# A change to a kernel

A Trainium2 kernel in Tile for eight cores. Each change is traced through the code before it is run; then its result is given, and at the end why.

## The inputs

From the reference program:

~~~python
D_MODEL = 1024
BATCH = 1
SEQ = 512
DEPTH = 1
CTX_LEN = 256
GRID_W = 64
GLA_HEADS = 4
GLA_DK = 128
GLA_DV = 256
GLA_RANK = 16
GLA_TAU = 16.0
GLA_CHUNK = 64
GLA_QK = GLA_HEADS * GLA_DK
GLA_V = GLA_HEADS * GLA_DV
RET_HEADS = 4
RET_DK = 128
RET_DV = 256
RET_CHUNK = 128
RET_QK = RET_HEADS * RET_DK
RET_V = RET_HEADS * RET_DV
ROPE_BASE = 10000.0
N_GROUPS = 4
EXPERTS_PER_GROUP = 8
N_EXPERTS = N_GROUPS * EXPERTS_PER_GROUP
TOP_K = 2
EXPERT_FF = 256
MOE_BLOCK = 128
NORM_EPS = 1e-6
IN_SPLITS = (GLA_QK, GLA_QK, GLA_V, GLA_V, GLA_RANK, GLA_RANK,
             RET_QK, RET_QK, RET_V, RET_V, D_MODEL, D_MODEL)
IN_WIDTH = sum(IN_SPLITS)
kernel_name = 'hybrid_gla_retention_hmoe_dit_block'
_drawn_inputs = setup_float32
def setup_float32(seed: int = 0) -> dict:
    key = jax.random.key(0)
    ks = jax.random.split(key, 24)
    def nrm(k, shape, scale):
        return jax.random.normal(k, shape, jnp.float32) * scale
    D = D_MODEL
    return {
        'x': nrm(ks[0], (BATCH, SEQ, D), 1.0),
        'c': nrm(ks[1], (BATCH, D), 1.0),
        'ctx': nrm(ks[2], (BATCH, CTX_LEN, D), 1.0),
        'c_ctx': nrm(ks[3], (D,), 1.0),
        'w_ada': nrm(ks[4], (DEPTH, D, 6 * D), D ** -0.5),
        'b_ada': nrm(ks[5], (DEPTH, 6 * D), 0.02),
        'norm_mix': 1.0 + nrm(ks[6], (DEPTH, D), 0.05),
        'norm_ffn': 1.0 + nrm(ks[7], (DEPTH, D), 0.05),
        'w_in': nrm(ks[8], (DEPTH, D, IN_WIDTH), D ** -0.5),
        'gla_lr_w': nrm(ks[9], (DEPTH, 2, GLA_RANK, GLA_QK), GLA_RANK ** -0.5),
        'gla_lr_b': nrm(ks[10], (DEPTH, 2, GLA_QK), 0.1),
        'gla_norm': 1.0 + nrm(ks[11], (DEPTH, GLA_DV), 0.05),
        'w_branch_gla': nrm(ks[12], (DEPTH, GLA_V, D), GLA_V ** -0.5),
        'w_branch_ret': nrm(ks[13], (DEPTH, RET_V, D), RET_V ** -0.5),
        'w_out': nrm(ks[14], (DEPTH, D, D), D ** -0.5),
        'w_router_group': nrm(ks[15], (DEPTH, D, N_GROUPS), D ** -0.5),
        'b_router_group': nrm(ks[16], (DEPTH, N_GROUPS), 0.01),
        'w_router_expert': nrm(ks[17], (DEPTH, D, N_EXPERTS), D ** -0.5),
        'b_router_expert': nrm(ks[18], (DEPTH, N_EXPERTS), 0.01),
        'w_expert_gate': nrm(ks[19], (DEPTH, N_EXPERTS, D, EXPERT_FF), D ** -0.5),
        'w_expert_up': nrm(ks[20], (DEPTH, N_EXPERTS, D, EXPERT_FF), D ** -0.5),
        'w_expert_down': nrm(ks[21], (DEPTH, N_EXPERTS, EXPERT_FF, D), EXPERT_FF ** -0.5),
        'norm_final': 1.0 + nrm(ks[22], (D,), 0.05),
    }
def setup_float32(seed=0):
    import zlib
    import numpy as np
    out = dict(_drawn_inputs(seed))
    spreads = {}
    factors = {'b_router_group': 5.789, 'b_router_expert': 2.854, 'gla_lr_b': 2.741}
    for name, (base, spread) in spreads.items():
        noise = np.random.default_rng([zlib.crc32(name.encode()), seed]).standard_normal(out[name].shape)
        drawn = base * np.exp(spread * noise) if base else spread * noise
        out[name] = __import__('jax').numpy.asarray(drawn.astype(out[name].dtype))
    for name, factor in factors.items():
        out[name] = (out[name] * factor).astype(out[name].dtype)
    return out
def setup_inputs():
    return {k: jnp.asarray(v).astype(jnp.bfloat16) for k, v in setup_float32(0).items()}
~~~

## The kernel

This version passes the check below. Parts that the changes do not touch are left out, as marked.

~~~python
import math
from contextlib import ExitStack
import ml_dtypes
import numpy as np
import concourse.bass as bass
from concourse import mybir
BF = mybir.dt.bfloat16
F32 = mybir.dt.float32
U16 = mybir.dt.uint16
I32 = mybir.dt.int32
F16 = mybir.dt.float16
ACT = mybir.ActivationFunctionType
ALU = mybir.AluOpType
AX = mybir.AxisListType
GROUPS = [list(range(8))]
EPS = 1e-6
WN = 128
PK = 256
def input_shard_spec():
    return {}
def _tables():
    p = np.arange(128)
    f = np.zeros((128, 320), np.float32)
    f[:, 0:128] = np.eye(128)
    same = (p[:, None] // 64 == p[None, :] // 64) & (p[:, None] % 32 == p[None, :] % 32)
# ... lines 26 to 34 left out
            perm[m - 32, m] = 1.0
    b[:, 128:256] = perm
    b[:, 256:384] = p[:, None] < p[None, :]
    b[:, 384:512] = p[None, :] < p[:, None]
    for m in range(128):
        b[m // 32 % 2, 1156 + m] = 1.0
        b[2 + m // 32 % 2, 1284 + m] = 1.0
    b[0:32, 512:640] = p[0:32, None] == p[None, :] % 32
    for v in range(4):
        for m in range(128):
            o = 4 * v + 2 * (m // 32 % 2)
            b[o:o + 2, 640 + v * 128 + m] = 1.0
    for c in range(4):
        b[4 + 2 * c:6 + 2 * c, 1152 + c] = 1.0
    rope = np.zeros((2, 128, 2, 512), np.float32)
    rope[0, :, 0, :] = 1.0
    t = np.arange(512)
    inv = 10000.0 ** (-np.arange(32, dtype=np.float32) / 32)
    for m in range(128):
        pos = (t // 64) if m < 64 else (t % 64)
        ang = pos.astype(np.float32) * inv[m % 32]
        rope[1, m, 0, :] = np.cos(ang)
        rope[1, m, 1, :] = np.sin(ang)
    core = np.zeros((8, 128, 4), np.float32)
    for r in range(8):
        h = r % 4
        if r < 4:
            core[r, :, 0] = 1.0
        else:
            core[r, :, 1] = 1.0
            for d, base in enumerate((-5.0, -5.5)):
                lg = math.log1p(-(2.0 ** (base - h))) * 16.0
                core[r, :, 2 + d] = lg - math.log(-math.expm1(lg))
    io = np.zeros((128, 516), np.float16)
    io[:, 0:512] = np.arange(1, 513)
    io[:, 512:516] = 1 + WN * np.arange(4)
    return f, b.astype(ml_dtypes.bfloat16), rope.astype(ml_dtypes.bfloat16), core, io
def kernel(tc, ins, outs):
    nc = tc.nc
    with ExitStack() as es:
        _body(tc, nc, ins, outs, es)
def _body(tc, nc, ins, outs, es):
    V, A, P, T, S = nc.vector, nc.scalar, nc.gpsimd, nc.tensor, nc.sync
    keep = es.enter_context(tc.sbuf_pool(name="keep", bufs=1))
    work = es.enter_context(tc.sbuf_pool(name="wk", bufs=2))
    psum = es.enter_context(tc.psum_pool(name="ps", bufs=1))
    cnt = [0]
    SHARE = {
        "x": "m8a", "wa2": "m8a", "weu1": "m8a",
        "hT": "m8b", "H2": "m8b", "R": "m8b", "wvg": "m8c", "wed0": "m8c",
        "oT0": "m8d", "xg": "m8d", "F": "m8d", "oT1": "m8e", "Gw": "m8e", "H2T": "m8d",
        "wo0": "m8f", "Y": "m8f", "wo1": "m8g", "part": "m8g",
        "xc": "m4a", "sgate": "m4a", "wa1": "m4b", "wm": "m4b", "th": "m4c", "St": "m4c",
        "w_k": "m2a", "hl": "m2a", "w_q": "m2b", "h2": "m2b", "rope": "m2c", "hf": "m2c", "vl": "m2d", "h2T": "m2d", "dg4": "m2d",
        "AT": "m1a", "h2b": "m1a", "lrl": "m1f", "a2h": "m2a", "of": "m1b", "pkc": "m1b", "dg2": "m1b", "shb": "m2c", "G": "m2d", "hid0": "kc0", "hid1": "kc1", "hid2": "first0", "Y3": "m2c", "St3": "m1f", "G3": "m1a", "lr512": "m1g", "osrc1": "m1g", "lr256": "m1h", "osrc2": "m1h", "oS1": "m1d", "nr4": "m1d", "dum": "m1c", "ysrc": "m1c",
    }
    WTAG = {"da": ("f512", 5), "dm": ("f512", 5), "xx": ("f512", 5), "r0": ("f512", 5), "ru": ("f512", 5), "a2": ("f512", 5),
            "nj": ("sqj", 2), "sqj": ("sqj", 2), "yg": ("f256", 3), "sil": ("f256", 3), "nb": ("f256", 3)}
    def sb(shape, dt=BF, name=None):
        cnt[0] += 1
        n = name or f"t{cnt[0]}"
        return keep.tile(shape, dt, name=n, tag=SHARE.get(n, n))
    kp = sb
    def wk(shape, dt=BF, tag="w"):
        cnt[0] += 1
        tg, bufs = WTAG.get(tag, (tag, 2))
        return work.tile(shape, dt, name=f"{tag}{cnt[0]}", tag=tg, bufs=bufs)
    def ps(shape, dt=F32, tag="ch"):
        cnt[0] += 1
        return psum.tile(shape, dt, name=f"ps{cnt[0]}", tag=tag, bufs={"ch": 4, "kq": 2, "pj": 2}[tag])
    SYNC = mybir.DependencyInfo(mybir.DependencyClass.Sync, mybir.DependencyReason.DATA)
    ORDER = mybir.DependencyInfo(mybir.DependencyClass.NoSync, mybir.DependencyReason.DATA)
    def after(inst, *deps, kind=SYNC):
        for d in deps:
            tc.add_manual_dep(inst.ins, d.ins.name, kind)
        return inst
    chain = []
    def load(out, in_, *deps, lag=4):
        d = S.dma_start(out=out, in_=in_)
        if len(chain) >= lag:
            after(d, chain[-lag])
        after(d, *deps)
        chain.append(d)
        if pend:
            after(S.dma_start(out=pend[0][0], in_=pend[0][1]), d, kind=ORDER)
            pend.pop(0)
        return d
    pend = []
    A.preload_act_table_set("natural_log_exp_and_others")
    tf, tb, trope, tcore, tio = _tables()
    d_io = nc.inline_tensor(tio, name="tab_io")
    d_f = nc.inline_tensor(tf, name="tab_f")
    d_b = nc.inline_tensor(tb, name="tab_b")
    d_rope = nc.inline_tensor(trope, name="tab_rope")
    d_core = nc.inline_tensor(tcore, name="tab_core")
    w_in = ins["w_in"][0]
    w_ada = ins["w_ada"][0]
    ct = sb([128, 2, 8], name="ct")
    A.dma_start(out=ct[:, 0], in_=ins["c"][0].rearrange("(p k) -> p k", k=8))
    A.dma_start(out=ct[:, 1], in_=ins["c_ctx"][:].rearrange("(p k) -> p k", k=8))
    cb = kp([128, 1412], name="cb")
    A.dma_start(out=cb[:, 0:128], in_=d_b[:, 0:128])
    ident = cb[:, 0:128]
    dum = kp([128, 512], name="dum")
    P.memset(dum[:], 0.0)
    def warm(n, *deps):
        p = ps([128, 512], tag="pj")
        for _ in range(n):
            after(T.matmul(p[:], lhsT=dum[:, 0:128], rhs=dum[:], start=True, stop=True), *deps, kind=ORDER)
    warm(11)
    pid = S.partition_id()
    typ = pid // 4
    hd = pid % 4
    wa1 = sb([128, 8, 256], name="wa1")
    S.dma_start(out=wa1[:], in_=w_ada[:, bass.ds(pid * 256, 256)].rearrange("(p k) c -> p k c", k=8))
    brow = sb([2, 128], name="brow")
    S.dma_start(out=brow[:], in_=ins["b_ada"][0, bass.ds(pid * 256, 256)].rearrange("(k p) -> k p", p=128))
    xc = sb([128, 2, 1024], name="xc")
    S.dma_start(out=xc[:], in_=ins["ctx"][0].rearrange("(t p) d -> p t d", p=128))
# ... lines 154 to 156 left out
    def xload(i, n=1):
        return S.dma_start(out=x[:, i:i + n], in_=ins["x"][0, i * 128:(i + n) * 128].rearrange("(t p) d -> p t d", p=128))
    xload(0)
    S.dma_start(out=vrow[8:10, :], in_=ins["gla_lr_b"][0, :, bass.ds(hd * 128, 128)])
    S.dma_start(out=vrow[10:12, :], in_=ins["gla_norm"][0].rearrange("(k p) -> k p", p=128))
    xload(1)
# ... lines 163 to 168 left out
    def rsqrt_a(out, in_, n, scale=1.0):
        t = wk([128, n], F32, tag=f"rs{n}")
        A.activation(out=t[:], in_=in_, func=ACT.Ln, bias=eps[:], scale=scale)
        return A.activation(out=out, in_=t[:], func=ACT.Exp, scale=-0.5)
    def rsqrt(out, in_, n, scale=None):
        t = wk([128, n], F32, tag=f"rs{n}")
        if scale is None:
            V.tensor_scalar(out=t[:], in0=in_, scalar1=EPS, scalar2=None, op0=ALU.add)
        else:
            V.tensor_scalar(out=t[:], in0=in_, scalar1=scale, scalar2=EPS, op0=ALU.mult, op1=ALU.add)
        P.tensor_tensor(out=out, in0=t[:], in1=mhalf[:, 0:n], op=ALU.pow)
    def exchange(dst, src, pat, kind, sizes=None):
        with tc.collective(replica_groups=GROUPS, shared_outs=[dst], sems=1) as cc:
            (recv,) = cc.sems
            n = cc.remote_dma_broadcast_einops(dst, src, remote_sem=recv, **{kind: pat}, **({"sizes": sizes} if sizes else {}))
            cc.wait_inc(recv, n, acquire=[dst])
# ... lines 185 to 187 left out
    V.tensor_scalar(out=ec[:], in0=ec[:], scalar1=1.0, scalar2=None, op0=ALU.add)
    V.reciprocal(ec[:], ec[:])
    scf = sb([128, 2, 8], F32, name="scf")
    V.tensor_tensor(out=scf[:].rearrange("p a b -> p (a b)"), in0=ec[:], in1=ctf, op=ALU.mult)
    sct = sb([128, 4, 8], name="sct")
    V.tensor_copy(sct[:, 0:2], scf[:])
    V.tensor_tensor(out=sct[:, 2:4], in0=scf[:], in1=sct[:, 0:2], op=ALU.subtract)
    pb = ps([128, 2], BF)
    T.transpose(pb[:], brow[:], ident[0:2, 0:2])
    bt = sb([128, 2], F32, name="bt")
    V.tensor_copy(bt[:], pb[:])
# ... lines 199 to 203 left out
    V.tensor_tensor(out=a1[:], in0=pa[:, :, 0:2], in1=bt[:].unsqueeze(2).to_broadcast([128, 2, 2]), op=ALU.add)
    a1i = V.tensor_tensor(out=a1[:], in0=pa[:, :, 2:4], in1=a1[:], op=ALU.add)
    a1g = sb([128, 8, 4], F32, name="a1g")
    warm(8, a1m)
    pv = ps([128, 12], BF)
    T.transpose(pv[:], vrow[:], ident[0:12, 0:12])
    vt = sb([128, 12], F32, name="vt")
    V.tensor_copy(vt[:], pv[:])
# ... lines 212 to 215 left out
    def small(out, in_, *deps):
        return after(S.dma_start(out=out, in_=in_), *(deps or (ami,)))
    chain.append(after(xload(2, 2), a1i))
    def wcols(off, n, dst):
        load(dst, w_in[:, bass.ds(off, n)].rearrange("(k p) c -> p k c", p=128), ami)
    wlr = sb([128, 8, 32], name="wlr")
    load(wlr[:], w_in[:, 3072:3104].rearrange("(k p) c -> p k c", p=128), ami)
# ... lines 223 to 225 left out
    P.memset(gw32[:], 0.0)
    small(core[:], d_core[bass.ds(pid, 1)].rearrange("o p f -> (o p) f"))
    for d in range(2):
        small(out=gw32[16 * d:16 * d + 16, d, :], in_=ins["gla_lr_w"][0, d, :, bass.ds(hd * 128, 128)])
    wvg = sb([128, 8, 512], name="wvg")
    wcols(1024 + pid * 256 + typ * 2080, 256, wvg[:, :, 0:256])
# ... lines 232 to 234 left out
    rope = sb([128, 2, 512], name="rope")
    load(rope[:], d_rope[bass.ds(typ, 1)].rearrange("o p a t -> (o p) a t"))
    wcols(2048 + pid * 256 + typ * 2080, 256, wvg[:, :, 256:512])
    def build_h(tiles, cc, hT, eng):
        nt = len(tiles)
        dg = sb([128, nt, 2, 128], name=f"dg{nt}")
        for t, xt in enumerate(tiles):
            ss = sb([128, 1], F32)
            jk = wk([128, 1024], BF, tag="sqj")
            if eng[t] == 0:
                A.activation(out=jk[:], in_=xt, func=ACT.Square, accum_out=ss[:])
# ... lines 246 to 250 left out
            rsqrt_a(rs[:], ss[:], 1, 1.0 / 1024)
            V.tensor_scalar(out=dg[:, t, 0], in0=ident, scalar1=rs[:], scalar2=None, op0=ALU.mult)
            V.scalar_tensor_tensor(out=dg[:, t, 1], in0=ident, scalar=rs[:], in1=dg[:, t, 0], op0=ALU.mult, op1=ALU.subtract)
        W = nt * 128
        for k in range(8):
            if nt == 2:
                if k % 2 == 0:
                    ptp = ps([128, 2, W], tag=("kq", "pj", "ch", "ch")[k // 2])
                pt = ptp[:, k % 2]
            else:
                pt = ps([128, W], tag=("kq", "pj", "ch", "ch")[k % 4])[:]
            for t, xt in enumerate(tiles):
                for v in range(2):
# ... lines 264 to 273 left out
    for j in range(2):
        load(wa2[:, 4 * j:4 * j + 4], w_ada[:, bass.ds(2048 + pid * 512, 512)].rearrange("(p k) c -> p k c", k=8)[:, 4 * j:4 * j + 4])
    def late_small(out, in_):
        pend.append((out, in_))
    ba2 = sb([2, 512], name="ba2")
    P.memset(ba2[:], 0.0)
    late_small(out=ba2[0:1], in_=ins["b_ada"][:, bass.ds(2048 + pid * 512, 512)])
    wm = sb([128, 2, 8, 128], name="wm")
    wcols(6176 + pid * 128, 128, wm[:, 0])
    wcols(7200 + pid * 128, 128, wm[:, 1])
    wb = kp([128, 16, 128], name="wb")
    for i, nm in enumerate(("w_branch_gla", "w_branch_ret")):
        load(wb[:, i * 8:i * 8 + 8, :], ins[nm][0, :, bass.ds(pid * 128, 128)].rearrange("(k p) c -> p k c", p=128))
    cf = kp([128, 320], F32, name="cf")
    load(cf[:], d_f[:, :])
    identf, fold, fold64 = cf[:, 0:128], cf[:, 128:256], cf[:, 256:320]
    xo = kp([128, 512], name="xo")
    for a in range(2):
        for h in range(2):
            late_small(out=xo[64 * a + 32 * h:64 * a + 32 * h + 32, :], in_=ins["x"][0, bass.ds(pid * 64 + 32 * a, 32), h * 512:h * 512 + 512])
    nr4 = kp([4, 512], name="nr4")
    late_small(out=nr4[0:2], in_=ins["norm_ffn"][0].rearrange("(h f) -> h f", h=2))
    late_small(out=nr4[2:4], in_=ins["norm_final"][:].rearrange("(h f) -> h f", h=2))
    nfr = kp([8, 128], name="nfr")
    late_small(out=nfr[:], in_=ins["norm_ffn"][0].rearrange("(k p) -> k p", p=128))
    io = kp([128, 516], F16, name="io")
    late_small(out=io[:], in_=d_io[:, :])
    wr = kp([128, 8, 36], name="wr")
    late_small(out=wr[:, :, 0:4], in_=ins["w_router_group"][0].rearrange("(k p) c -> p k c", p=128))
# ... lines 303 to 309 left out
    def expert_load(nm, dst, e):
        load(dst, ins[nm][0, bass.ds(pid + 8 * e, 1)].rearrange("o (k p) c -> p (o k) c", p=128))
    weg = sb([128, 4, 8, 256], name="weg")
    weu = [sb([128, 2, 8, 256], name="weu0"), None]
    wed = [None, sb([128, 2, 2, 1024], name="wed1")]
    for e in range(4):
        expert_load("w_expert_gate", weg[:, e], e)
    for e in range(2):
        expert_load("w_expert_up", weu[0][:, e], e)
    for e in range(2):
        expert_load("w_expert_down", wed[1][:, e], e + 2)
    pgw = ps([128, 2, 128])
    T.matmul(pgw[:].rearrange("p d c -> p (d c)"), lhsT=cb[0:32, 512:640], rhs=gw32[:].rearrange("p d c -> p (d c)"), start=True, stop=True)
    gwm = sb([128, 2, 128], name="gwm")
    V.tensor_scalar(out=gwm[:], in0=pgw[:], scalar1=isg, scalar2=None, op0=ALU.mult)
    bz = sb([128, 2], F32, name="bz")
    V.scalar_tensor_tensor(out=bz[:], in0=vt[:, 8:10], scalar=isg, in1=core[:, 2:4], op0=ALU.mult, op1=ALU.add)
    gn = sb([128, 2], F32, name="gn")
    V.tensor_scalar(out=gn[:], in0=vt[:, 10:12], scalar1=isg, scalar2=isr, op0=ALU.mult, op1=ALU.add)
    def projT(w, h, W, m=128, dep=None, tag="pj"):
        p = ps([m, W], tag=tag)
        for k in range(8):
            mm = T.matmul(p[:], lhsT=w[:, k, :], rhs=h[:, k, :], start=k == 0, stop=k == 7)
            if dep is not None:
                after(mm, dep, kind=ORDER)
        return p
    Eall = [sb([128, 6, 2], F32), sb([128, 6, 2], F32)]
    last_exp = []
    def low_rank(h, W):
        plr = ps([128, W], tag="pj")
        for k in range(2):
            for g in range(4):
                T.matmul(plr[32 * g:32 * g + 32, :], lhsT=wlr[:, 2 * g + k, :], rhs=h[:, 2 * g + k, :], start=k == 0, stop=k == 1)
        lr = sb([128, W], name=f"lr{W}")
        A.copy(lr[:], plr[:])
        return lr
    def decays(lr, W, need_q, at, d):
        n = W // 128
        out = []
        for d in (d,):
            pz = ps([128, W])
            T.matmul(pz[:], lhsT=gwm[:, d, :], rhs=lr[:], start=True, stop=True)
            a = wk([128, W], F32, tag="da")
            A.activation(out=a[:], in_=pz[:], func=ACT.Abs, bias=bz[:, d:d + 1])
# ... lines 354 to 358 left out
            P.memset(ce[:, 0:1], 0.0)
            V.tensor_tensor_scan(out=ce[:, 1:W + 1], data0=m[:], data1=a[:], initial=0.0, op0=ALU.add, op1=ALU.subtract)
            xx = wk([128, n, 128], F32, tag="xx")
            src = ce[:, 1:W + 1] if d == 0 else ce[:, 0:W]
            mid = ce[:, 0:W].rearrange("p (n c) -> p n c", c=128)[:, :, 64:65]
            (V if need_q else P).tensor_tensor(out=xx[:], in0=src.rearrange("p (n c) -> p n c", c=128), in1=mid.to_broadcast([128, n, 128]), op=ALU.subtract)
            V.tensor_scalar(out=xx[:], in0=xx[:], scalar1=1280.0, scalar2=-1280.0, op0=ALU.min, op1=ALU.max)
            sg = 1.0 if d == 0 else -1.0
# ... lines 367 to 373 left out
            df = sb([128, 2 * n], F32)
            V.tensor_tensor(out=df[:], in0=ce[:, 64:W + 1:64], in1=ce[:, 0:W:64], op=ALU.subtract)
            o = at[d]
            last_exp.append(A.activation(out=Eall[d][:, o:o + n].rearrange("p n c -> p (n c)"), in_=df[:], func=ACT.Exp, scale=1.0 / 16))
# ... lines 378 to 381 left out
    for d in range(2):
        dl.append(decays(lrl, 512, True, (2, 0), d))
        dc.append(decays(lrc, 256, False, (0, 4), d))
    def ktrans(kk, n, eng):
        p = ps([128, n, 128], BF)
        for i in range(n):
            T.transpose(p[:, i], kk[:, i * 128:i * 128 + 128], ident)
        t = sb([128, n, 128])
        if eng == 0:
            A.copy(t[:], p[:])
        else:
            V.tensor_copy(t[:], p[:])
        return t
    def rope_apply(w, scale):
        p = projT(w, hT, 512, tag="kq")
        t = wk([128, 512], BF, tag="rt")
        A.activation(out=t[:], in_=p[:], func=ACT.Copy)
        r0 = wk([128, 512], F32, tag="r0")
        V.scalar_tensor_tensor(out=r0[:], in0=p[:], scalar=scale, in1=rope[:, 0], op0=ALU.mult, op1=ALU.mult)
        pp = ps([128, 512])
        T.matmul(pp[:], lhsT=cb[:, 128:256], rhs=t[:], start=True, stop=True)
        u = wk([128, 512], F32, tag="ru")
        V.scalar_tensor_tensor(out=u[:], in0=pp[:], scalar=scale, in1=rope[:, 1], op0=ALU.mult, op1=ALU.mult)
# ... lines 405 to 410 left out
    for k in range(8):
        T.matmul(pa2[:], lhsT=sct[:, 0:3:2, k], rhs=wa2[:, k, :], start=k == 0, stop=False)
    T.matmul(pa2[:], lhsT=cb[0:2, 0:2], rhs=ba2[:], start=False, stop=True)
    a2h = wk([2, 1024], tag="sqj")
    A.copy(a2h[:, 0:512], pa2[:])
    V.tensor_tensor(out=a2h[:, 512:1024], in0=pa2[:], in1=a2h[:, 0:512], op=ALU.subtract)
    a2g = sb([16, 1024], name="a2g")
    exchange(a2g[:], a2h[:], "R p f -> S (R p) f", "repeat")
# ... lines 419 to 427 left out
        V.tensor_tensor(out=t[:], in0=pk[:], in1=dc[d]["ek"][:], op=ALU.mult)
        kc.append(t)
    vc = sb([128, 2, 256], name="vc")
    pvc = ps([128, 2, 256], tag="pj")
    for t in range(2):
        for k in range(8):
# ... lines 434 to 439 left out
        V.tensor_tensor(out=t[:], in0=kr[:], in1=dl[d]["ek"][:], op=ALU.mult)
# ... lines 441 to 448 left out
    for t in range(2):
        p = ps([128, 2, 256], tag="pj")
        for b in range(2):
            for k in range(8):
# ... lines 453 to 458 left out
        V.tensor_tensor(out=dd[:], in0=ef[:, 1:10:2], in1=ef[:, 2:12:2], op=ALU.mult)
# ... lines 460 to 462 left out
    for n in range(5):
        for d in range(2):
# ... lines 465 to 471 left out
            p = ps([128, 256])
            T.matmul(p[:], lhsT=kT[:, i], rhs=vv[:, i], start=True, stop=prev[d] is None)
            if prev[d] is not None:
                T.matmul(p[:], lhsT=ident, rhs=prev[d][:], start=False, stop=True)
            s = sb([128, 256], name="first0" if n == 0 and d == 0 else None)
            if d == 0:
# ... lines 478 to 484 left out
    for d in range(2):
        p = ps([128, 4, 128])
        for i in range(4):
            sl = slice(i * 128, i * 128 + 128)
            lastA = T.matmul(p[:, i], lhsT=kk[d][:, sl], rhs=qq[d][:, sl], start=True, stop=True)
        pA.append(p)
    AT = sb([128, 4, 128], name="AT")
# ... lines 492 to 495 left out
    for t in range(2):
        p = ps([128, 2, 256], tag="pj")
        for b in range(2):
            for k in range(8):
                T.matmul(p[:, b], lhsT=hT[:, k, (2 * t + b) * 128:(2 * t + b) * 128 + 128], rhs=wvg[:, k, 256:512], start=k == 0, stop=k == 7)
        last_gate.append(after(A.activation(out=sgate[:, 2 * t:2 * t + 2], in_=p[:], func=ACT.Silu), pre18, kind=ORDER))
    wed[0] = sb([128, 2, 2, 1024], name="wed0")
    for e in range(2):
        expert_load("w_expert_down", wed[0][:, e], e)
    oTt = [sb([128, 2, 8, 256], name=f"oT{i}") for i in range(2)]
    oT = [oTt[i // 2][:, i % 2] for i in range(4)]
# ... lines 507 to 512 left out
    for n, i in enumerate(order):
# ... lines 514 to 516 left out
        p = po[i] = pp2[:, n % 2]
        T.matmul(p, lhsT=AT[:, i], rhs=vl[:, i], start=True, stop=False)
        T.matmul(p, lhsT=qq[0][:, sl], rhs=Sin[0][i][:], start=False, stop=False)
        last_po = T.matmul(p, lhsT=qq[1][:, sl], rhs=Sin[1][i][:], start=False, stop=True)
        bs = wk([128, 6], F32, tag="st")
        V.bn_stats(out=bs[:], in_=p)
        V.bn_aggr(out=mv[:, i], in_=bs[:])
    e2 = sb([128, 4], F32, name="e2")
    V.scalar_tensor_tensor(out=e2[:], in0=mv[:, :, 0], scalar=isg, in1=mv[:, :, 0], op0=ALU.mult, op1=ALU.mult)
    V.scalar_tensor_tensor(out=e2[:], in0=e2[:], scalar=EPS, in1=mv[:, :, 1], op0=ALU.add, op1=ALU.add)
    mu = sb([128, 4], F32, name="mu")
    V.tensor_scalar(out=mu[:], in0=mv[:, :, 0], scalar1=isr, scalar2=-1.0, op0=ALU.mult, op1=ALU.mult)
# ... lines 529 to 531 left out
    V.tensor_tensor(out=nmu[:], in0=mu[:], in1=rso[:], op=ALU.mult)
    for n, i in enumerate(order):
# ... lines 534 to 536 left out
        else:
            A.activation(out=nb[:], in_=po[i], func=ACT.Identity, scale=rso[:, i:i + 1], bias=nmu[:, i:i + 1])
        on = wk([128, 256], BF, tag="on")
        V.tensor_tensor(out=on[:], in0=nb[:], in1=sgate[:, i], op=ALU.mult)
        pt = ps([128, 2, 128], BF)
        for b in range(2):
            T.transpose(pt[:, b], on[:, b * 128:b * 128 + 128], ident)
        o = sb([128, 2, 128], name=f"osrc{i}")
        last_o.append(A.activation(out=o[:, 0], in_=pt[:, 0], func=ACT.Copy, scale=gn[:, 0:1]))
        V.tensor_scalar(out=o[:, 1], in0=pt[:, 1], scalar1=gn[:, 1:2], scalar2=None, op0=ALU.mult)
# ... lines 547 to 550 left out
        last_gate.append(after(A.activation(out=th[:, b], in_=p[:], func=ACT.Tanh, scale=0.5), pre18, kind=ORDER))
    pre6 = after(A.preload_act_table_set("natural_log_exp_and_others"), *last_gate, *last_o, kind=ORDER)
    with tc.collective(replica_groups=GROUPS, shared_outs=[oT[i] for i in range(4)], sems=4) as cc:
        sems = list(cc.sems)
        ns = []
# ... lines 556 to 566 left out
        V.scalar_tensor_tensor(out=yg[:], in0=th[:, :, i * 128:i * 128 + 128], scalar=1.0, in1=p[:], op0=ALU.add, op1=ALU.mult)
        V.tensor_tensor(out=ysrc[:, i * 128:i * 128 + 128], in0=yg[:, 0], in1=yg[:, 1], op=ALU.add)
# ... lines 569 to 571 left out
    for v in range(2):
        p = ps([128, 512])
        T.matmul(p[:], lhsT=cb[0:4, 1156 + v * 128:1284 + v * 128], rhs=nr4[:], start=True, stop=True)
        A.copy(nf2[:, v], p[:])
    bc = kp([128, 4, 512], F32, name="bc")
    for v in range(4):
        p = ps([128, 512])
        sel = cb[0:16, 640 + v * 128:768 + v * 128]
        T.matmul(p[:], lhsT=sel, rhs=a2g[:, 0:512], start=True, stop=False)
        T.matmul(p[:], lhsT=sel, rhs=a2g[:, 512:1024], start=False, stop=True)
        if v == 2:
            V.scalar_tensor_tensor(out=bc[:, v], in0=p[:], scalar=1.0, in1=nf2[:, 0], op0=ALU.add, op1=ALU.mult)
# ... lines 584 to 593 left out
    C = kp([128, 17], name="C")
    P.memset(C[:, 0:1], 0.0)
    ones = kp([128, 128], name="ones")
    P.memset(ones[:], 1.0)
    pn = ps([128, 8], BF)
    T.transpose(pn[:], nfr[:], ident[0:8, 0:8])
    nfc = sb([128, 8], F32, name="nfc")
    V.tensor_copy(nfc[:], pn[:])
# ... lines 602 to 608 left out
    V.scalar_tensor_tensor(out=A2c[:], in0=cc4[:, 1].rearrange("p h i -> p (h i)"), scalar=1.0, in1=nfc[:], op0=ALU.add, op1=ALU.mult)
    wrm = kp([128, 8, 36], F32, name="wrm")
    V.tensor_tensor(out=wrm[:], in0=wrf[:], in1=A2c[:].unsqueeze(2).to_broadcast([128, 8, 36]), op=ALU.mult)
# ... lines 612 to 614 left out
    for k in range(8):
        T.matmul(pcs[:], lhsT=shb[:, k], rhs=wrf[:, k], start=k == 0, stop=False)
    T.matmul(pcs[:], lhsT=onef[:], rhs=brf[:], start=False, stop=True)
    cst = kp([64, 36], F32, name="cst")
    V.tensor_copy(cst[:], pcs[:])
# ... lines 620 to 626 left out
    V.tensor_tensor(out=hl[:], in0=ph[:], in1=bc[:, 0], op=ALU.mult)
    V.tensor_tensor(out=hl[:], in0=hl[:], in1=xo[:], op=ALU.add)
    jk = wk([128, 512], BF, tag="nj")
    s1 = wk([128, 1], F32, tag="ns")
    A.activation(out=jk[:], in_=hl[:], func=ACT.Square, accum_out=s1[:])
    pf = ps([128, 2])
    T.matmul(pf[:, 0:1], lhsT=fold, rhs=s1[:], start=True, stop=True)
    T.matmul(pf[0:64, 1:2], lhsT=fold64, rhs=s1[:], start=True, stop=True)
    r2 = sb([128, 1], F32, name="r2")
    after(rsqrt_a(r2[:], pf[:, 0:1], 1), pre6, kind=ORDER)
# ... lines 637 to 641 left out
    V.scalar_tensor_tensor(out=h2[:], in0=hl[:], scalar=r2[:], in1=bc[:, 2], op0=ALU.mult, op1=ALU.mult)
    h2b = sb([128, 512], name="h2b")
    V.tensor_tensor(out=h2b[:], in0=h2[:], in1=bc[:, 1], op=ALU.add)
    H2 = sb([128, 8, 512], name="H2")
    exchange(H2[:], h2b[:], "R (q p) f -> S (R p) q f", "repeat", {"p": 16})
    pt = ps([128, 4, 128])
    for i in range(4):
# ... lines 649 to 658 left out
    V.scalar_tensor_tensor(out=lg[:], in0=pl[:], scalar=r2t[:], in1=cst[:], op0=ALU.mult, op1=ALU.add)
    nm = sb([64, 8], F32, name="nm")
    V.tensor_reduce(out=nm[:, 0:1], in_=lg[:, 0:4], axis=AX.X, op=ALU.max)
    oh = sb([64, 4], F32, name="oh")
    V.tensor_scalar(out=oh[:], in0=lg[:, 0:4], scalar1=nm[:, 0:1], scalar2=None, op0=ALU.is_ge)
    gd = sb([64, 4], F32, name="gd")
    V.tensor_scalar(out=gd[:], in0=lg[:, 0:4], scalar1=nm[:, 0:1], scalar2=None, op0=ALU.subtract)
    eg = sb([64, 4], F32, name="eg")
    x1 = A.activation(out=eg[:], in_=gd[:], func=ACT.Exp, accum_out=nm[:, 2:3])
    se = sb([64, 4, 8], F32, name="se")
    V.tensor_tensor(out=se[:], in0=lg[:, 4:36].rearrange("p (g e) -> p g e", g=4), in1=oh[:].unsqueeze(2).to_broadcast([64, 4, 8]), op=ALU.mult)
    sel = sb([64, 8], F32, name="sel")
    V.tensor_reduce(out=sel[:], in_=se[:].rearrange("p g e -> p e g"), axis=AX.X, op=ALU.add)
    top = sb([64, 8], F32, name="top")
    V.max(out=top[:], in_=sel[:])
    ed = sb([64, 8], F32, name="ed")
    V.tensor_scalar(out=ed[:], in0=sel[:], scalar1=top[:, 0:1], scalar2=None, op0=ALU.subtract)
    ex = sb([64, 8], F32, name="ex")
    x2 = A.activation(out=ex[:], in_=ed[:], func=ACT.Exp)
    m2 = sb([64, 8], F32, name="m2")
    V.scalar_tensor_tensor(out=m2[:], in0=sel[:], scalar=top[:, 1:2], in1=ex[:], op0=ALU.is_ge, op1=ALU.mult, accum_out=nm[:, 4:5])
    V.tensor_tensor(out=nm[:, 5:6], in0=nm[:, 4:5], in1=nm[:, 2:3], op=ALU.mult)
    V.reciprocal(nm[:, 6:7], nm[:, 5:6])
    V.tensor_scalar(out=m2[:], in0=m2[:], scalar1=nm[:, 6:7], scalar2=None, op0=ALU.mult)
    wt = sb([64, 8, 4], name="wt")
    V.tensor_tensor(out=wt[:], in0=m2[:].unsqueeze(2).to_broadcast([64, 8, 4]), in1=oh[:].unsqueeze(1).to_broadcast([64, 8, 4]), op=ALU.mult)
    after(A.preload_act_table(ACT.Silu), x1, x2, kind=ORDER)
    WT = sb([128, 4, 4], name="WT")
    exchange(WT[:], wt[:], "R (j p) S e -> S (R p) j e", "rearrange", {"p": 16})
    MT = sb([128, 4, 4], name="MT")
    wej = WT[:].rearrange("p j e -> p e j")
    V.tensor_scalar(out=MT[:], in0=wej, scalar1=0.0, scalar2=None, op0=ALU.is_gt)
    V.tensor_tensor_scan(out=C[:, 1:17], data0=MT[:].rearrange("p e j -> p (e j)"), data1=z16[:], initial=0.0, op0=ALU.add, op1=ALU.add)
    pq = ps([128, 21])
    T.matmul(pq[:, 0:16], lhsT=cb[:, 256:384], rhs=MT[:].rearrange("p e j -> p (e j)"), start=True, stop=False)
    T.matmul(pq[:, 0:16], lhsT=ones[:], rhs=C[:, 0:16], start=False, stop=True)
    T.matmul(pq[:, 16:21], lhsT=ones[:], rhs=C[:, 0:17:4], start=True, stop=True)
    pos = pq[:, 0:16].rearrange("p (e j) -> p e j", j=4)
    S1 = sb([128, 4, 4], F32, name="S1")
    V.scalar_tensor_tensor(out=S1[:], in0=pos, scalar=1.0, in1=MT[:], op0=ALU.add, op1=ALU.mult)
    slot = sb([128, 4], F32, name="slot")
    V.tensor_reduce(out=slot[:], in_=S1[:].rearrange("p e j -> p j e"), axis=AX.X, op=ALU.add)
    G = sb([128, 4, PK], name="G")
    for j in range(4):
        V.tensor_scalar(out=G[:, j], in0=io[:, 0:PK], scalar1=slot[:, j:j + 1], scalar2=None, op0=ALU.is_equal)
    offi = sb([1, 8], I32, name="offi")
    V.tensor_scalar(out=offi[:, 0:5], in0=pq[0:1, 16:21], scalar1=float(PK), scalar2=None, op0=ALU.min)
    reg = [0] + [T.value_load(offi[0:1, e:e + 1], min_val=0, max_val=PK) for e in range(1, 4)]
    off = sb([128, 5], F32, name="off")
    V.tensor_copy(off[:], pq[:, 16:21])
    cnt_ = sb([128, 5], F32, name="cnt")
    V.tensor_tensor(out=cnt_[:, 0:4], in0=off[:, 1:5], in1=off[:, 0:4], op=ALU.subtract)
    ov = sb([1, 8], F32, name="ov")
    V.tensor_scalar(out=ov[:, 0:4], in0=cnt_[0:1, 0:4], scalar1=float(WN), scalar2=None, op0=ALU.is_gt)
    V.tensor_reduce(out=ov[:, 4:5], in_=ov[:, 0:4], axis=AX.X, op=ALU.max)
    V.tensor_scalar(out=ov[:, 5:6], in0=off[0:1, 4:5], scalar1=float(PK), scalar2=2.0, op0=ALU.is_gt, op1=ALU.mult)
    V.tensor_tensor(out=ov[:, 4:5], in0=ov[:, 4:5], in1=ov[:, 5:6], op=ALU.max)
    ovi = sb([1, 8], I32, name="ovi")
    V.tensor_copy(ovi[:, 0:5], ov[:, 0:5])
    dpos = sb([128, 4, 4], F32, name="dpos")
    V.tensor_tensor(out=dpos[:], in0=pos, in1=off[:, 0:4].unsqueeze(2).to_broadcast([128, 4, 4]), op=ALU.subtract)
    cov = sb([128, 4, 4], F32, name="cov")
    V.scalar_tensor_tensor(out=cov[:], in0=dpos[:], scalar=float(WN), in1=MT[:], op0=ALU.is_lt, op1=ALU.mult)
    V.scalar_tensor_tensor(out=cov[:], in0=pos, scalar=float(PK), in1=cov[:], op0=ALU.is_lt, op1=ALU.mult)
    S2 = sb([128, 4, 4], F32, name="S2")
    V.tensor_tensor(out=S2[:], in0=dpos[:], in1=io[:, 512:516].unsqueeze(2).to_broadcast([128, 4, 4]), op=ALU.add)
    V.tensor_tensor(out=S2[:], in0=S2[:], in1=cov[:], op=ALU.mult)
    row = sb([128, 4], F32, name="row")
    V.tensor_reduce(out=row[:], in_=S2[:].rearrange("p e j -> p j e"), axis=AX.X, op=ALU.add)
    wtok = sb([128, 4], F32, name="wtok")
    V.tensor_reduce(out=wtok[:], in_=WT[:], axis=AX.X, op=ALU.add)
    Gw = sb([128, 4, 4 * WN], name="Gw")
    for j in range(4):
        V.tensor_scalar(out=Gw[:, j], in0=io[:, 0:4 * WN], scalar1=row[:, j:j + 1], scalar2=wtok[:, j:j + 1], op0=ALU.is_equal, op1=ALU.mult)
    xg = sb([128, 8, PK + WN], name="xg")
    P.memset(xg[:, :, PK:], 0.0)
    part = sb([128, 8, 512], name="part")
    P.memset(part[:], 0.0)
    pgu = [ps([128, 4, WN]) for _ in range(4)]
    def gate_up(p, e, k, win):
        for w_i, w in enumerate((weg[:, e], weu[e // 2][:, e % 2])):
            for b in range(2):
                T.matmul(p[:, w_i * 2 + b], lhsT=w[:, k, b * 128:b * 128 + 128], rhs=win, start=k + w_i + b == 0, stop=k == 7 and w_i + b == 2)
    def gu(k):
        for e in range(4):
            gate_up(pgu[e], e, k, xg[:, k, bass.ds(reg[e], WN)])
    for i in range(8):
        p = ps([128, PK], tag=("pj", "kq")[i % 2])
        for j in range(4):
            T.matmul(p[:], lhsT=H2[:, j // 2 * 4 + i // 4 * 2 + j % 2, (i % 4) * 128:(i % 4) * 128 + 128], rhs=G[:, j], start=j == 0, stop=j == 3)
        if i % 2 == 0:
            V.tensor_copy(xg[:, i, 0:PK], p[:])
        else:
            A.copy(xg[:, i, 0:PK], p[:])
        if i > 0:
            gu(i - 1)
    gu(7)
    St = sb([128, 4, 512], name="St")
    cnt_h = [3, 2, 1, 0]
    def hidden(p, width, rare=False):
        s = wk([128, 2, width], F32, tag="sil")
        A.activation(out=s[:], in_=p[:, 0:2], func=ACT.Silu)
        t = wk([128, 2, width], BF, tag="on") if rare else sb([128, 2, width], name=f"hid{cnt_h.pop()}")
        V.tensor_tensor(out=t[:], in0=s[:], in1=p[:, 2:4], op=ALU.mult)
        return t
    def down(out, h, e, mm=WN):
        for c in range(2):
            py = ps([128, 512], tag=("pj", "kq")[c])
            for b in range(2):
                T.matmul(py[0:mm], lhsT=h[:, b], rhs=wed[e // 2][:, e % 2, b, c * 512:c * 512 + 512], start=b == 0, stop=b == 1)
            if c == 0:
                A.copy(out[0:mm, 0:512], py[0:mm])
            else:
                V.tensor_copy(out[0:mm, 512:1024], py[0:mm])
    def weights_by_slot(out, w):
        p = ps([128, 4, 128], BF)
        for j in range(4):
            T.transpose(p[0:WN, j], w[:, j], ident)
        V.tensor_copy(out, p[0:WN].rearrange("p a b -> p (a b)"))
    hid = [hidden(pgu[e], WN) for e in range(4)]
    for e in range(4):
        weights_by_slot(St[0:WN, e], Gw[:, :, e * WN:e * WN + WN])
    Y = sb([128, 4, 1024], name="Y")
    for e in range(4):
        down(Y[:, e], hid[e], e)
    ENG = [mybir.EngineType.PE, mybir.EngineType.Activation, mybir.EngineType.DVE, mybir.EngineType.Pool, mybir.EngineType.SP]
    over = nc.values_load(ovi[0:1, 4:5], min_val=0, max_val=2)
    with tc.If(over == 1):
        S3 = sb([128, 4, 4], F32, name="S3")
        V.tensor_tensor(out=S3[:], in0=MT[:], in1=cov[:], op=ALU.subtract)
        V.scalar_tensor_tensor(out=S3[:], in0=dpos[:], scalar=float(1 - WN), in1=S3[:], op0=ALU.add, op1=ALU.mult)
        G3 = sb([128, 4, WN], name="G3")
        St3 = sb([128, 512], name="St3")
        Y3 = sb([128, 1024], name="Y3")
        for e in range(4):
            long = nc.values_load(ovi[0:1, e:e + 1], min_val=0, max_val=1)
            with tc.If(long != 0):
                start = T.value_load(offi[0:1, e:e + 1], min_val=0, max_val=PK - WN)
                p3 = ps([128, 4, WN])
                for k in range(8):
                    gate_up(p3, e, k, xg[:, k, bass.ds(start + WN, WN)])
                h3 = hidden(p3, WN, True)
                for j in range(4):
                    V.tensor_scalar(out=G3[:, j], in0=io[:, 0:WN], scalar1=S3[:, e, j:j + 1], scalar2=wtok[:, j:j + 1], op0=ALU.is_equal, op1=ALU.mult)
                weights_by_slot(St3[0:WN], G3)
                down(Y3, h3, e)
                for a in range(2):
                    for j in range(2):
                        for h in range(2):
                            p = ps([128, 512], tag=("ch", "kq")[h])
                            t = 2 * a + j
                            T.matmul(p[:], lhsT=St3[0:WN, t * 128:t * 128 + 128], rhs=Y3[0:WN, h * 512:h * 512 + 512], start=True, stop=True)
                            V.tensor_tensor(out=part[:, 4 * a + 2 * h + j], in0=p[:], in1=part[:, 4 * a + 2 * h + j], op=ALU.add)
    with tc.If(over == 2):
        wd = sb([128, 4, 4], F32, name="wd")
        V.tensor_tensor(out=wd[:], in0=MT[:], in1=cov[:], op=ALU.subtract)
        V.tensor_tensor(out=wd[:], in0=wd[:], in1=wej, op=ALU.mult)
        H2T = sb([128, 8, 512], name="H2T")
        for i in range(8):
            p = ps([128, 4, 128], BF)
            for j in range(4):
                T.transpose(p[:, j], H2[:, j // 2 * 4 + i // 4 * 2 + j % 2, (i % 4) * 128:(i % 4) * 128 + 128], ident)
            V.tensor_copy(H2T[:, i], p[:].rearrange("p a b -> p (a b)"))
        for e in range(4):
            for t in range(4):
                p3 = ps([128, 4, 128])
                for k in range(8):
                    gate_up(p3, e, k, H2T[:, k, t * 128:t * 128 + 128])
                h3 = hidden(p3, 128, True)
                for h in range(2):
                    p = ps([128, 512], tag=("pj", "kq")[h])
                    for b in range(2):
                        T.matmul(p[:], lhsT=h3[:, b], rhs=wed[e // 2][:, e % 2, b, h * 512:h * 512 + 512], start=b == 0, stop=b == 1)
                    q = t // 2 * 4 + 2 * h + t % 2
                    V.scalar_tensor_tensor(out=part[:, q], in0=p[:], scalar=wd[:, e, t:t + 1], in1=part[:, q], op0=ALU.mult, op1=ALU.add)
    R = sb([128, 8, 512], name="R")
    F = sb([128, 8, 512], name="F")
    hf = sb([128, 512], F32, name="hf")
    of = sb([128, 512], name="of")
    out_v = outs[0][0].rearrange("(r a l) (h f) -> a h l r f", a=2, l=32, h=2)
    for a in range(2):
        for j in range(2):
            for h in range(2):
                p = ps([128, 512], tag=("ch", "kq")[h])
                for e in range(4):
                    T.matmul(p[:], lhsT=St[0:WN, e, (2 * a + j) * 128:(2 * a + j) * 128 + 128], rhs=Y[0:WN, e, h * 512:h * 512 + 512], start=e == 0, stop=e == 3)
                q = 4 * a + 2 * h + j
                V.tensor_tensor(out=part[:, q], in0=p[:], in1=part[:, q], op=ALU.add)
        exchange(R[64 * a:64 * a + 64], part[:, 4 * a:4 * a + 4], "R (S p) q f -> S (q p) R f", "rearrange", {"p": 16})
    for a in range(2):
        rows = slice(64 * a, 64 * a + 64)
        pr = ps([128, 512], tag="pj")
        for r in range(8):
            T.matmul(pr[rows, :], lhsT=ident[rows, rows], rhs=R[rows, r], start=r == 0, stop=r == 7)
        V.tensor_tensor(out=hf[rows, :], in0=pr[rows, :], in1=bc[rows, 3], op=ALU.mult)
        V.tensor_tensor(out=hf[rows, :], in0=hf[rows, :], in1=hl[rows, :], op=ALU.add)
        jk = wk([128, 512], BF, tag="nj")
        s1 = wk([128, 1], F32, tag="ns")
        A.activation(out=jk[rows, :], in_=hf[rows, :], func=ACT.Square, accum_out=s1[rows, :])
        pf = ps([128, 1], tag="pj")
        T.matmul(pf[rows, :], lhsT=fold[rows, rows], rhs=s1[rows, :], start=True, stop=True)
        t = wk([128, 1], F32, tag="fe")
        V.tensor_scalar(out=t[rows, :], in0=pf[rows, :], scalar1=EPS, scalar2=None, op0=ALU.add)
        r3 = wk([128, 1], F32, tag="r3")
        P.tensor_tensor(out=r3[rows, :], in0=t[rows, :], in1=mhalf[rows, 0:1], op=ALU.pow)
        V.scalar_tensor_tensor(out=of[rows, :], in0=hf[rows, :], scalar=r3[rows, :], in1=nf2[rows, 1], op0=ALU.mult, op1=ALU.mult)
        exchange(F[rows], of[rows, :], "R p f -> S p R f", "repeat")
        for h in range(2):
            S.dma_start(out=out_v[a, h], in_=F[64 * a + 32 * h:64 * a + 32 * h + 32])
~~~

## The check

Each version is built for the chip and then run in the instruction-level simulator with its race detector on. The run must end, and the outputs must be finite and agree with the reference within bounds. A version can fail by a data race, a semaphore race, a deadlock, NaN or inf, wrong values, a read of memory that it has not written, or a refusal by the build. The simulator fills memory that was never written with NaN and refuses most reads of bytes that still belong to an earlier tile. Tile gives a tile its slot at its first write; tiles of one tag take their slots in the order in which the code first writes them, while other ready work may be reordered; a deadlock over slots is found when the kernel is built.

## Change 1, to the kernel above

~~~diff
--- before.py
+++ after.py
@@ -715,6 +715,7 @@
     V.tensor_tensor(out=ov[:, 4:5], in0=ov[:, 4:5], in1=ov[:, 5:6], op=ALU.max)
     ovi = sb([1, 8], I32, name="ovi")
     V.tensor_copy(ovi[:, 0:5], ov[:, 0:5])
+    over = nc.values_load(ovi[0:1, 4:5], min_val=0, max_val=2)
     dpos = sb([128, 4, 4], F32, name="dpos")
     V.tensor_tensor(out=dpos[:], in0=pos, in1=off[:, 0:4].unsqueeze(2).to_broadcast([128, 4, 4]), op=ALU.subtract)
     cov = sb([128, 4, 4], F32, name="cov")
@@ -781,56 +782,55 @@
     Y = sb([128, 4, 1024], name="Y")
     for e in range(4):
         down(Y[:, e], hid[e], e)
-    ENG = [mybir.EngineType.PE, mybir.EngineType.Activation, mybir.EngineType.DVE, mybir.EngineType.Pool, mybir.EngineType.SP]
-    over = nc.values_load(ovi[0:1, 4:5], min_val=0, max_val=2)
-    with tc.If(over == 1):
-        S3 = sb([128, 4, 4], F32, name="S3")
-        V.tensor_tensor(out=S3[:], in0=MT[:], in1=cov[:], op=ALU.subtract)
-        V.scalar_tensor_tensor(out=S3[:], in0=dpos[:], scalar=float(1 - WN), in1=S3[:], op0=ALU.add, op1=ALU.mult)
-        G3 = sb([128, 4, WN], name="G3")
-        St3 = sb([128, 512], name="St3")
-        Y3 = sb([128, 1024], name="Y3")
-        for e in range(4):
-            long = nc.values_load(ovi[0:1, e:e + 1], min_val=0, max_val=1)
-            with tc.If(long != 0):
-                start = T.value_load(offi[0:1, e:e + 1], min_val=0, max_val=PK - WN)
-                p3 = ps([128, 4, WN])
-                for k in range(8):
-                    gate_up(p3, e, k, xg[:, k, bass.ds(start + WN, WN)])
-                h3 = hidden(p3, WN, True)
+    with tc.If(over != 0, preferred_fallthrough_block=False):
+        with tc.If(over == 1) as one:
+            S3 = sb([128, 4, 4], F32, name="S3")
+            V.tensor_tensor(out=S3[:], in0=MT[:], in1=cov[:], op=ALU.subtract)
+            V.scalar_tensor_tensor(out=S3[:], in0=dpos[:], scalar=float(1 - WN), in1=S3[:], op0=ALU.add, op1=ALU.mult)
+            G3 = sb([128, 4, WN], name="G3")
+            St3 = sb([128, 512], name="St3")
+            Y3 = sb([128, 1024], name="Y3")
+            for e in range(4):
+                long = nc.values_load(ovi[0:1, e:e + 1], min_val=0, max_val=1)
+                with tc.If(long != 0):
+                    start = T.value_load(offi[0:1, e:e + 1], min_val=0, max_val=PK - WN)
+                    p3 = ps([128, 4, WN])
+                    for k in range(8):
+                        gate_up(p3, e, k, xg[:, k, bass.ds(start + WN, WN)])
+                    h3 = hidden(p3, WN, True)
+                    for j in range(4):
+                        V.tensor_scalar(out=G3[:, j], in0=io[:, 0:WN], scalar1=S3[:, e, j:j + 1], scalar2=wtok[:, j:j + 1], op0=ALU.is_equal, op1=ALU.mult)
+                    weights_by_slot(St3[0:WN], G3)
+                    down(Y3, h3, e)
+                    for a in range(2):
+                        for j in range(2):
+                            for h in range(2):
+                                p = ps([128, 512], tag=("ch", "kq")[h])
+                                t = 2 * a + j
+                                T.matmul(p[:], lhsT=St3[0:WN, t * 128:t * 128 + 128], rhs=Y3[0:WN, h * 512:h * 512 + 512], start=True, stop=True)
+                                V.tensor_tensor(out=part[:, 4 * a + 2 * h + j], in0=p[:], in1=part[:, 4 * a + 2 * h + j], op=ALU.add)
+        with one.Else():
+            wd = sb([128, 4, 4], F32, name="wd")
+            V.tensor_tensor(out=wd[:], in0=MT[:], in1=cov[:], op=ALU.subtract)
+            V.tensor_tensor(out=wd[:], in0=wd[:], in1=wej, op=ALU.mult)
+            H2T = sb([128, 8, 512], name="H2T")
+            for i in range(8):
+                p = ps([128, 4, 128], BF)
                 for j in range(4):
-                    V.tensor_scalar(out=G3[:, j], in0=io[:, 0:WN], scalar1=S3[:, e, j:j + 1], scalar2=wtok[:, j:j + 1], op0=ALU.is_equal, op1=ALU.mult)
-                weights_by_slot(St3[0:WN], G3)
-                down(Y3, h3, e)
-                for a in range(2):
-                    for j in range(2):
-                        for h in range(2):
-                            p = ps([128, 512], tag=("ch", "kq")[h])
-                            t = 2 * a + j
-                            T.matmul(p[:], lhsT=St3[0:WN, t * 128:t * 128 + 128], rhs=Y3[0:WN, h * 512:h * 512 + 512], start=True, stop=True)
-                            V.tensor_tensor(out=part[:, 4 * a + 2 * h + j], in0=p[:], in1=part[:, 4 * a + 2 * h + j], op=ALU.add)
-    with tc.If(over == 2):
-        wd = sb([128, 4, 4], F32, name="wd")
-        V.tensor_tensor(out=wd[:], in0=MT[:], in1=cov[:], op=ALU.subtract)
-        V.tensor_tensor(out=wd[:], in0=wd[:], in1=wej, op=ALU.mult)
-        H2T = sb([128, 8, 512], name="H2T")
-        for i in range(8):
-            p = ps([128, 4, 128], BF)
-            for j in range(4):
-                T.transpose(p[:, j], H2[:, j // 2 * 4 + i // 4 * 2 + j % 2, (i % 4) * 128:(i % 4) * 128 + 128], ident)
-            V.tensor_copy(H2T[:, i], p[:].rearrange("p a b -> p (a b)"))
-        for e in range(4):
-            for t in range(4):
-                p3 = ps([128, 4, 128])
-                for k in range(8):
-                    gate_up(p3, e, k, H2T[:, k, t * 128:t * 128 + 128])
-                h3 = hidden(p3, 128, True)
-                for h in range(2):
-                    p = ps([128, 512], tag=("pj", "kq")[h])
-                    for b in range(2):
-                        T.matmul(p[:], lhsT=h3[:, b], rhs=wed[e // 2][:, e % 2, b, h * 512:h * 512 + 512], start=b == 0, stop=b == 1)
-                    q = t // 2 * 4 + 2 * h + t % 2
-                    V.scalar_tensor_tensor(out=part[:, q], in0=p[:], scalar=wd[:, e, t:t + 1], in1=part[:, q], op0=ALU.mult, op1=ALU.add)
+                    T.transpose(p[:, j], H2[:, j // 2 * 4 + i // 4 * 2 + j % 2, (i % 4) * 128:(i % 4) * 128 + 128], ident)
+                V.tensor_copy(H2T[:, i], p[:].rearrange("p a b -> p (a b)"))
+            for e in range(4):
+                for t in range(4):
+                    p3 = ps([128, 4, 128])
+                    for k in range(8):
+                        gate_up(p3, e, k, H2T[:, k, t * 128:t * 128 + 128])
+                    h3 = hidden(p3, 128, True)
+                    for h in range(2):
+                        p = ps([128, 512], tag=("pj", "kq")[h])
+                        for b in range(2):
+                            T.matmul(p[:], lhsT=h3[:, b], rhs=wed[e // 2][:, e % 2, b, h * 512:h * 512 + 512], start=b == 0, stop=b == 1)
+                        q = t // 2 * 4 + 2 * h + t % 2
+                        V.scalar_tensor_tensor(out=part[:, q], in0=p[:], scalar=wd[:, e, t:t + 1], in1=part[:, q], op0=ALU.mult, op1=ALU.add)
     R = sb([128, 8, 512], name="R")
     F = sb([128, 8, 512], name="F")
     hf = sb([128, 512], F32, name="hf")
~~~

### Trace

1. The diff, hunk by hunk.
 - Hunk 1 adds `over = nc.values_load(ovi[0:1, 4:5], min_val=0, max_val=2)` straight after `V.tensor_copy(ovi[:, 0:5], ov[:, 0:5])`. It touches the registers and the SBUF tile `ovi` [1, 8] int32.
 - Hunk 2 removes the list `ENG` and the later load of `over`.
 - Hunk 2 also wraps the two overflow bodies in `with tc.If(over != 0, preferred_fallthrough_block=False):`. The body for `over == 1` becomes `tc.If(over == 1) as one`, and the body for `over == 2` becomes `one.Else()`.
 - Tiles in the first body: `S3`, `G3` (m1a), `St3` (m1f), `Y3` (m2c), reads of `xg` (m8d), adds into `part` (m8g).
 - Tiles in the second body: `wd`, `H2T` (m8d), reads of `H2`, adds into `part`.
 - PSUM tags ch, kq and pj are used in both bodies as before.

2. Is the moved load preceded by its bytes? `ovi[:, 0:5]` is written by the `V.tensor_copy` on the line above, and column 4 lies inside 0:5. `ov[:, 0:4]` comes from the `is_gt` on `cnt_`, column 4 from the `max` reduction and then the `max` with column 5. All four writers precede the copy. Columns 5 to 7 are never written, and no load reads them. Tile derives the semaphore wait from the write of `ovi`, so the read is ordered.

3. Can the early load stall the engines in a cycle? The load puts a value on each engine, so each waits for the copy on VectorE. That copy depends on `pq` from TensorE, on `off` and on `C`, which descend from `WT`, received by an exchange already complete in program order. The Pool memsets of `xg` and `part`, the `A.copy` calls and the TensorE gathers come later, and none of them feeds `ovi`. TensorE already loads `offi` a few lines earlier. No cycle arises here.

4. Is `ENG` read anywhere afterwards? Nothing is left out after its definition, and no printed line names it. Its removal is harmless. `over` is assigned before all three comparisons.

5. Does the condition logic keep its meaning? The columns give 0 or 1 from `is_gt` and 0 or 2 from column 5, so `over` is in {0, 1, 2}.
 - `over` = 0: outer body skipped, as before.
 - `over` = 1: first body runs, second does not.
 - `over` = 2: the Else runs.
 The `Else` directly follows its `If`, as the construct demands. Arithmetic in both bodies is the same text, only indented; `q`, `4 * a + 2 * h + j`, and the `e`, `t` loops are untouched. Values do not change.

6. Space: all tiles keep their names, hence their `SHARE` tags and shapes. S3 and wd remain [128, 4, 4] F32 with their own tags. No growth.

7. PSUM tags in the bodies. Before them, the four `pgu` tiles on ch are read by `hidden`, the `weights_by_slot` tiles on ch are copied out, and the `down` tiles on pj and kq are evacuated. All their readers lie before the outer If, so all slots can be free on entry. In the first body, `p3` is read by `hidden` and each `p` by an add in the same inner block. In the Else, each `p` and `p3` is again consumed in place. Each is created and last read within its own block, so no hold on ch, kq or pj crosses from one branch to the other.

8. The SBUF tags that the first body takes. `G3` on m1a follows `AT` and `h2b`; the printed readers of `h2b` are the exchange into `H2`, long before. `St3` on m1f follows `lrl`, read by `decays`. `Y3` on m2c follows `rope` and `shb`; `shb` is read by the `pcs` matmuls. All predecessors have their last printed read before the outer If. These slots are free on entry.

9. The m8d tag. It has one slot (`keep` has bufs=1), taken in code order by `oT0`, `xg`, `H2T`, `F`. `xg` is created and written outside the outer If, by `P.memset(xg[:, :, PK:], 0.0)` and the gathers. Its last read in code order is inside the first branch: `gate_up(p3, e, k, xg[:, k, bass.ds(start + WN, WN)])`, under `tc.If(long != 0)`. `H2T` is first written in the Else by `V.tensor_copy(H2T[:, i], ...)`, i = 0 first.

10. When can `xg` give the slot up? A tile's release depends on all its accessors, including the reads in the first branch. Before the change the two Ifs were separate units: the first If ended, the release of `xg` could stand between them, and `tc.If(over == 2)` then gave the slot to `H2T`.

11. Can the release still stand there? The reader and the new owner now sit inside one outer If, which is scheduled as a discrete unit that outside instructions cannot enter. The `Else` must directly follow the `If`, so nothing fits between the branches. If the release of `xg`, a tile of the enclosing level, belongs to that level, it comes after the whole outer If. The first write of `H2T` inside the Else needs it earlier. The outer unit cannot finish without the Else, and the Else cannot be scheduled without the slot. That is a cycle over slot m8d, met when the kernel is built and independent of the run-time value of `over`.

12. Could the release sit inside the first branch instead? Then `H2T` would wait for a release on a path that excludes its own path. The code alone does not fix where the release is placed; if the builder treats the two branches as exclusive, the slot passes over and the kernel builds.

13. Other tiles shared by both branches. `part` is read and written in both by VectorE, but keeps its own slot, with no new owner until the end. `H2` (m8b) is read in the Else, and `R` (m8b) first written after the outer If, so its release can fall after the unit. `F` likewise follows `H2T` after the outer If. `weg`, `weu` and `wed` are only read. Only m8d changes owner inside the unit.

14. Weighing: the moved load, the condition logic, values, space and PSUM all close. The open fault is m8d, where `H2T` takes over from `xg` inside the unit that holds the last read of `xg`. It does not depend on the input or on timing. The forecast is a slot deadlock at build time, with a pass as the alternative if the release may be placed within a branch.

Verdict before the run: it deadlocks (chance of passing: 42 in 100).

### Result

The version deadlocked.

~~~text
concourse.bass_interp.DeadlockException: Deadlock detected!
Tile H2T_1968 (needed by I-1974, InstTensorCopy from kernel.py::821) is waiting for a slot of tag 'm8d' of pool 'keep' (bufs=1); all of that tag's slots are held by xg_1287.
Tile ps404_1993 (needed by I-1994, InstMatmult from kernel.py::820) is waiting for a slot of tag 'ch' of pool 'ps' (bufs=4); all of that tag's slots are held by ps400_1969, ps401_1975, ps402_1981, ps403_1987.
If the tiles on a line above must be live at the same time, raise bufs= for their tag or give some of them another tag.
Core 0, ins I-1995, InstMatmult from kernel.py::820 deadlocked waiting for instruction I-1994, InstMatmult from kernel.py::820 to start in instruction I-1995
Core 0, ins I-1996, InstMatmult from kernel.py::820 deadlocked waiting for instruction I-1995, InstMatmult from kernel.py::820 to start in instruction I-1996
Core 0, ins I-1998, InstTensorCopy from kernel.py::821 deadlocked waiting for instruction I-1997, InstMatmult from kernel.py::820 to complete in instruction I-1998
Core 0, ins I-1998, InstTensorCopy from kernel.py::821 deadlocked waiting for instruction I-1994, InstMatmult from kernel.py::820 to complete in instruction I-1998
Core 0, ins I-1998, InstTensorCopy from kernel.py::821 deadlocked waiting for instruction I-1995, InstMatmult 
~~~

## Trying a fix

Step 11 found it: `H2T_1968`, needed by copy I-1974, waits for m8d, held by `xg_1287`. `ps404_1993` waits on ch behind ps400 to ps403, whose copies wait for `H2T`. `H2T` needs a slot freed before the outer If: m8e, since `Gw` is last read before it.

~~~diff
--- before.py
+++ after.py
@@ -83,5 +83,5 @@
         "x": "m8a", "wa2": "m8a", "weu1": "m8a",
         "hT": "m8b", "H2": "m8b", "R": "m8b", "wvg": "m8c", "wed0": "m8c",
-        "oT0": "m8d", "xg": "m8d", "F": "m8d", "oT1": "m8e", "Gw": "m8e", "H2T": "m8d",
+        "oT0": "m8d", "xg": "m8d", "F": "m8d", "oT1": "m8e", "Gw": "m8e", "H2T": "m8e",
         "wo0": "m8f", "Y": "m8f", "wo1": "m8g", "part": "m8g",
         "xc": "m4a", "sgate": "m4a", "wa1": "m4b", "wm": "m4b", "th": "m4c", "St": "m4c",
~~~

The last read of `Gw` is in `weights_by_slot`, before the outer If, so m8e is free on entry. `oT1` and `H2T` both take 8192 bytes per partition, so the tag does not grow. `F` now follows `xg` on m8d after the unit. No later tile takes m8e. The remaining risk is a second fault inside the merged unit, perhaps over registers or the small work tags, which the deadlock hid. Chance of passing: 87 in 100.

The patched version passed the check.

The run confirms that the slot cycle is gone and that the merged unit builds; the patched version was not run on a chip. The one-word tag change cures the fault and keeps the whole change. On m8e `H2T` waits for `Gw`, whose last reads already precede the outer If. A tag of its own for `H2T` is another place to mend, at 8192 more bytes per partition, a total not tested.

## Why change 1 failed

A tile gives up its slot only after all its accessors, and pool `keep` has one slot per tag. The outer If is scheduled as one unit, which holds the inner If and its Else, so a slot does not pass from a tile written outside and read in the first arm to a tile first written in the Else. Before the change, `tc.If(over == 1)` and `tc.If(over == 2)` were separate units, and the slot could change hands between them.

On a chip. The build stops while the instructions are being ordered, so no program exists and nothing reaches a chip.

The trace in hindsight. The forecast was right, by the right cause, in steps 9 to 11. Step 4 errs in "all three comparisons": the changed code compares `over` twice, `over != 0` and `over == 1`. Step 13 errs in "Only m8d changes owner inside the unit": `G3` on m1a, `St3` on m1f and `Y3` on m2c also take slots there, as step 8 says. Step 8's "`St3` on m1f follows `lrl`" is not supported: `low_rank` names its tile `lr{W}`, so for W = 512 it is `lr512`, which `SHARE` puts on m1g, and no printed line makes a tile named `lrl`. Step 11 left the place of the release conditional and step 12 left the alternative open. The failed run settles that the slot does not pass from one arm to the other; the patched version builds once `H2T` takes a slot whose previous owner is finished before the unit.

To carry over. When an If and its Else share tags, check each tag for a tile first written in the Else that can get a slot only from an outside tile read in the first arm. With more than one slot the same holds once none of the others is free.
